# A change to a kernel

A Trainium2 kernel in Tile. Each change is traced through the code before it is run; then its result is given, and at the end why.

## The inputs

From the reference program:

~~~python
D_MODEL = 1024
BATCH = 1
SEQ = 1024
DEPTH = 2
HEAD_DIM = 64
ROPE_THETA = 10000.0
Q_BLOCK = 128
NORM_EPS = 1e-6
NEG_INF = -1e30
BIG = 1e30
NSA_HEADS = 8
NSA_GROUPS = 2
NSA_HPG = NSA_HEADS // NSA_GROUPS
CMP_BLOCK = 32
CMP_STRIDE = 16
SEL_BLOCK = 64
SEL_TOPK = 16
WINDOW = 512
NSA_Q_CHUNK = 64
DIFF_HEADS = 4
DIFF_VDIM = 2 * HEAD_DIM
SB_HEADS = D_MODEL // HEAD_DIM
SB_WIDTH = SB_HEADS * HEAD_DIM
FFN_HIDDEN = -(-(8 * D_MODEL) // (3 * 256)) * 256
NSA_Q_W = NSA_HEADS * HEAD_DIM
NSA_KV_W = NSA_GROUPS * HEAD_DIM
NSA_GATE_W = 3 * NSA_HEADS
DIFF_QK_W = DIFF_HEADS * 2 * HEAD_DIM
DIFF_V_W = DIFF_HEADS * DIFF_VDIM
EVEN_SIZES = (NSA_Q_W, NSA_KV_W, NSA_KV_W, NSA_KV_W, NSA_KV_W, NSA_KV_W, NSA_KV_W,
              NSA_GATE_W, DIFF_QK_W, DIFF_QK_W, DIFF_V_W)
EVEN_IN = sum(EVEN_SIZES)
EVEN_OUT = NSA_HEADS * HEAD_DIM + DIFF_HEADS * DIFF_VDIM
N_EVEN = (DEPTH + 1) // 2
N_ODD = DEPTH // 2
kernel_name = "nsa_diff_stickbreaking_hybrid"
def setup_inputs(seed: int = 0) -> dict:
    key = jax.random.key(seed)
    ks = jax.random.split(key, 24)
    d = D_MODEL
    return {
        "x": _nrm(ks[0], (BATCH, SEQ, d), 1.0),
        "norm_mix": 1.0 + _nrm(ks[1], (DEPTH, d), 0.02),
        "norm_ffn": 1.0 + _nrm(ks[2], (DEPTH, d), 0.02),
        "norm_final": 1.0 + _nrm(ks[3], (d,), 0.02),
        "even_w_in": _nrm(ks[4], (N_EVEN, d, EVEN_IN), d ** -0.5),
        "even_w_out": _nrm(ks[5], (N_EVEN, EVEN_OUT, d), EVEN_OUT ** -0.5),
        "cmp_pos_k": _nrm(ks[6], (N_EVEN, CMP_BLOCK, HEAD_DIM), 0.3),
        "cmp_w_k": _nrm(ks[7], (N_EVEN, CMP_BLOCK * HEAD_DIM, HEAD_DIM), (CMP_BLOCK * HEAD_DIM) ** -0.5),
        "cmp_pos_v": _nrm(ks[8], (N_EVEN, CMP_BLOCK, HEAD_DIM), 0.3),
        "cmp_w_v": _nrm(ks[9], (N_EVEN, CMP_BLOCK * HEAD_DIM, HEAD_DIM), (CMP_BLOCK * HEAD_DIM) ** -0.5),
        "diff_lq1": _nrm(ks[10], (N_EVEN, HEAD_DIM), 0.1),
        "diff_lk1": _nrm(ks[11], (N_EVEN, HEAD_DIM), 0.1),
        "diff_lq2": _nrm(ks[12], (N_EVEN, HEAD_DIM), 0.1),
        "diff_lk2": _nrm(ks[13], (N_EVEN, HEAD_DIM), 0.1),
        "diff_subln": 1.0 + _nrm(ks[14], (N_EVEN, DIFF_VDIM), 0.02),
        "odd_w_in": _nrm(ks[15], (N_ODD, d, 3 * SB_WIDTH), d ** -0.5),
        "odd_w_out": _nrm(ks[16], (N_ODD, SB_WIDTH, d), SB_WIDTH ** -0.5),
        "ffn_w_gate": _nrm(ks[17], (DEPTH, d, FFN_HIDDEN), d ** -0.5),
        "ffn_w_up": _nrm(ks[18], (DEPTH, d, FFN_HIDDEN), d ** -0.5),
        "ffn_w_down": _nrm(ks[19], (DEPTH, FFN_HIDDEN, d), FFN_HIDDEN ** -0.5),
    }
def setup_inputs(seed=0):
    import zlib
    import numpy as np
    out = dict(_drawn_inputs(seed))
    spreads = {}
    factors = {'norm_ffn': 3.044,
     'norm_final': 3.002,
     'cmp_pos_k': 8.0,
     'diff_lq1': 8.0,
     'diff_subln': 4.751}
    for name, (base, spread) in spreads.items():
        noise = np.random.default_rng([zlib.crc32(name.encode()), seed]).standard_normal(out[name].shape)
        drawn = base * np.exp(spread * noise) if base else spread * noise
        out[name] = __import__('jax').numpy.asarray(drawn.astype(out[name].dtype))
    for name, factor in factors.items():
        out[name] = (out[name] * factor).astype(out[name].dtype)
    return out
~~~

## The kernel

This version passes the check below. Parts that the changes do not touch are left out, as marked.

~~~python
import math
from contextlib import ExitStack
import numpy as np
import concourse.bass as bass
import concourse.tile as tile
from concourse import mybir
from concourse.masks import make_identity
from concourse._compat import with_exitstack
F32 = mybir.dt.float32
F32R = mybir.dt.float32r
BF16 = mybir.dt.bfloat16
AF = mybir.ActivationFunctionType
ALU = mybir.AluOpType
AX = mybir.AxisListType
PSUM = bass.MemoryType.PSUM
DRAM = bass.MemoryType.DRAM
S = 1024
D = 1024
NT = S // 128
KT = D // 128
FH = 2816
HT = FH // 128
KE = 6
NE = 1024
EPS = 1e-6
NEG = -1e30
PAIRED = (0, 4, 1, 5, 2, 6, 3, 7)
LAM_INIT = 0.8 - 0.6 * math.exp(-0.3 * 0)
SCALE = 64 ** -0.5
# ... lines 30 to 32 left out
def trunk(ctx: ExitStack, tc: tile.TileContext, x, norm_mix, norm_ffn, norm_final,
# ... lines 34 to 39 left out
    cp = ctx.enter_context(tc.tile_pool(name="cp", bufs=1))
    hp = ctx.enter_context(tc.tile_pool(name="hp", bufs=1))
    wp = ctx.enter_context(tc.tile_pool(name="wp", bufs=3))
    ps = ctx.enter_context(tc.tile_pool(name="ps", bufs=2, space=PSUM))
    dp = ctx.enter_context(tc.tile_pool(name="dp", bufs=1, space=DRAM))
    def pool(name, bufs):
        return tc.tile_pool(name=name, bufs=bufs, reuse_waits="tile")
    def ps_s(name):
        return ps.tile([128, 2, 512], F32, name=name, tag="s", bufs=2)
    def ps_t(name):
        return ps.tile([128, 512], F32, name=name, tag="t", bufs=3)
    def ps_o(name):
        return ps.tile([128, 512], F32, name=name, tag="o", bufs=1)
    def ps_pj(name):
        return ps.tile([128, 512], F32, name=name, tag="t", bufs=3)
    def ps_s0(name):
        return ps_s(name)[:, 0, :]
    lone = (ps_s0, ps_o, ps_s0)
    ident = cp.tile([128, 128], F32, name="ident")
    make_identity(nc, ident)
    ident_r = cp.tile([128, 128], F32R, name="ident_r")
    nc.vector.tensor_copy(ident_r, ident)
    ident_b = cp.tile([128, 128], BF16, name="ident_b")
    nc.vector.tensor_copy(ident_b, ident)
    zero = cp.tile([128, 128], F32, name="zero")
    nc.vector.memset(zero, 0.0)
    def mask_tile(name, pattern, base, cmul, op, shape):
        m = cp.tile(shape, BF16, name=name)
        nc.gpsimd.memset(m, 0.0)
        nc.gpsimd.affine_select(m, m, pattern=pattern, compare_op=op, fill=NEG,
                                base=base, channel_multiplier=cmul)
        return m
# ... lines 72 to 74 left out
    def load_w(src, row0, nkt, segs, name, lo_eng=None, wpool=None):
        n = sum(w for _, w in segs)
        kpu = min(nkt, 1024 // n)
        units = []
        for k0 in range(0, nkt, kpu):
            kn = min(kpu, nkt - k0)
            raw = wp.tile([128, 1024], F32, name=f"{name}r{k0}", tag="raw", bufs=3)
            rv = raw[:, :kn * n].rearrange("p (k n) -> p k n", n=n)
            c = 0
            for off, w in segs:
                nc.sync.dma_start(
                    rv[:, :, c:c + w],
                    src[row0 + k0 * 128:row0 + (k0 + kn) * 128, off:off + w]
                    .rearrange("(k p) n -> p k n", p=128))
                c += w
            hi = (wpool or wp).tile([128, 1024], F32R, name=f"{name}h{k0}", tag="whi")
            lo = (wpool or wp).tile([128, 1024], F32R, name=f"{name}l{k0}", tag="wlo")
            nc.gpsimd.tensor_scalar(hi[:, :kn * n], raw[:, :kn * n], 1.0, 1.0,
                                    op0=ALU.mult, op1=ALU.mult)
            (lo_eng or nc.vector).tensor_tensor(lo[:, :kn * n], raw[:, :kn * n],
                                    hi[:, :kn * n].bitcast(F32), op=ALU.subtract)
            units.append((hi, lo))
        def at(kt):
            hi, lo = units[kt // kpu]
            j = (kt % kpu) * n
            return hi[:, j:j + n], lo[:, j:j + n]
        return at
    def mm3(o, a, b, start, stop, onto=False):
        nc.tensor.matmul(o, a[0], b[0], start=start, stop=False, skip_group_check=onto)
        nc.tensor.matmul(o, a[0], b[1], start=False, stop=False, skip_group_check=onto)
        nc.tensor.matmul(o, a[1], b[0], start=False, stop=stop, skip_group_check=onto)
    def unit8(name, b, f, hl):
        return hp.tile([128, 4, 512], F32R, name=name, tag=f"h{b}{f}{hl}")
    def new_hf(name, f):
        return tuple([unit8(f"{name}{hl}{f}{b}", b, f, hl) for b in range(2)] for hl in "hl")
    def new_h(name):
        return [new_hf(name, f) for f in range(2)]
    def h_tok(h, kt, tt):
        hi, lo = h[tt // 4]
        c = (tt % 4) * 128
        return hi[kt // 4][:, kt % 4, c:c + 128], lo[kt // 4][:, kt % 4, c:c + 128]
    def h_half(h, kt, f):
        return h[f][0][kt // 4][:, kt % 4, :], h[f][1][kt // 4][:, kt % 4, :]
    def alt(pf, i):
        return pf[i % len(pf)] if pf else None
    def proj_tok(h, tt, w, n, name, p=None):
        o = ps_pj(name) if p is None else p(name)
        for kt in range(KT):
            mm3(o[:, :n], h_tok(h, kt, tt), w(kt), kt == 0, kt == KT - 1)
        return o
    zc = cp.tile([128, 1], F32, name="zc")
    nc.vector.memset(zc, 0.0)
    mhalf = cp.tile([128, 1], F32, name="mhalf")
    nc.vector.memset(mhalf, -0.5)
    def rstd_of(sp, ss, n, name):
        v = sp.tile([128, 1], F32, name=f"{name}v", tag="rsv", bufs=4)
        nc.vector.tensor_scalar(v, ss, 1.0 / n, EPS, op0=ALU.mult, op1=ALU.add)
        r = sp.tile([128, 1], F32, name=f"{name}r", tag="rsr", bufs=4)
        nc.gpsimd.tensor_tensor(r, v, mhalf, op=ALU.pow)
        return r
    def load_gain(sp, row, name, tag="gain", bufs=1):
        g = sp.tile([128, D], F32, name=name, tag=tag, bufs=bufs)
        nc.sync.dma_start(g, row.partition_broadcast(128))
        return g
    def norm_tile(sp, xt, gain, name, tag="ny", bufs=2):
        y = sp.tile([128, D], F32, name=f"{name}y", tag=tag, bufs=bufs)
        ss = sp.tile([128, 1], F32, name=f"{name}ss", tag="nss", bufs=4)
        nc.scalar.activation(y, xt, AF.Square, accum_out=ss)
        r = rstd_of(sp, ss, D, name)
        nc.vector.scalar_tensor_tensor(y, xt, r, gain, op0=ALU.mult, op1=ALU.mult)
        return y
    def put_h(h, y, tt, name):
        for b in range(2):
            t = ps_t(f"{name}t{b}")
            tv = t.rearrange("p (k c) -> p k c", c=128)
            for k in range(4):
                nc.tensor.transpose(tv[:, k, :], y[:, (b * 4 + k) * 128:(b * 4 + k + 1) * 128], ident)
            hi, lo = h[tt // 4]
            c = (tt % 4) * 128
            hs = hi[b][:, :, c:c + 128]
            nc.scalar.copy(hs, tv)
            nc.vector.tensor_tensor(lo[b][:, :, c:c + 128], tv, hs.bitcast(F32), op=ALU.subtract)
# ... lines 157 to 173 left out
    def like(p, sv, c0, nk):
        v = p[:, c0:c0 + nk]
        return v if len(sv.shape) == 2 else v.rearrange("p (b n) -> p b n", b=2)
    def softmax(sm, sv, pv, name, clamp=False):
        nmx = sm.tile([128, 1], F32, name=f"{name}m", tag="nmx", bufs=8)
# ... lines 179 to 182 left out
        rs = sm.tile([128, 1], F32, name=f"{name}s", tag="rs", bufs=8)
# ... lines 184 to 186 left out
        r = sm.tile([128, 1], F32, name=f"{name}r", tag="rr", bufs=8)
        nc.vector.reciprocal(r, rs)
        return rs, r
    def run_segments(segs):
        pend = []
        def push(u):
            pend.append(u)
            for st in range(4):
                for d in range(min(len(pend), 6)):
                    v = pend[-1 - d]
                    if v and v[st] and v[4][st] == d:
                        v[st]()
        for units, fills, n, skip, *spread in segs:
            work = list(fills)
            taken = 0
            def step():
                while work:
                    try:
                        next(work[0])
                        return True
                    except StopIteration:
                        work.pop(0)
                return False
            for i, u in enumerate(units):
                push(u)
                want = -(-(spread or [n])[0] * (i + 1 - skip) // max(1, len(units) - skip))
# ... lines 213 to 218 left out
    oT_d = dp.tile([KT, 128, S], F32, name="oT_d")
    x1_d = dp.tile([S, D], F32, name="x1_d")
    def even_attention(op):
# ... lines 222 to 226 left out
        sub = ap.tile([128, 128], F32, name="sub", bufs=1)
        nlam = ap.tile([128, 1], F32, name="nlam", bufs=1)
        h = new_h("ha")
        with pool("na", 2) as np_:
            for tt in range(NT):
                xt = np_.tile([128, D], F32, name=f"xa{tt}", tag="xa", bufs=3)
# ... lines 233 to 237 left out
        rope = a0.tile([128, NT, 160], F32, name="rope", bufs=1)
        nc.sync.dma_start(rope, rope_tab.rearrange("(t p) c -> p t c", p=128))
        gates = a0.tile([128, NT, 24], F32, name="gates", bufs=1)
        m_cmp = a0.tile([128, NT, 128], BF16, name="m_cmp", bufs=1)
        nc.gpsimd.memset(m_cmp, 0.0)
        nc.gpsimd.affine_select(m_cmp, m_cmp, pattern=[[128, NT], [-16, 128]],
                                compare_op=ALU.is_ge, fill=NEG, base=-31, channel_multiplier=1)
        w_in = even_w_in[0]
        def rope_on(src, n, tt, dst, name, scaled=False):
            nh = n // 64
            t1 = a0.tile([128, 256], F32, name=f"{name}t1", tag="rt1", bufs=1)
            t2 = a0.tile([128, 256], F32, name=f"{name}t2", tag="rt2", bufs=1)
# ... lines 250 to 258 left out
            nc.vector.tensor_tensor(
                t2[:, :n].rearrange("p (h t d) -> p h t d", t=2, d=32),
                src.rearrange("p (h t d) -> p h t d", t=2, d=32)[:, :, ::-1, :],
                ssn.rearrange("p h (t d) -> p h t d", t=2), op=ALU.mult)
            nc.gpsimd.tensor_tensor(dst, t1[:, :n], t2[:, :n], op=ALU.add)
        def q_chunk(c0, name, done, pf=None):
            w = load_w(w_in, 0, KT, [(c0, 256)], name, nc.gpsimd)
            q = ap.tile([128, NT, 256], F32, name=f"{name}qn", tag="qn", bufs=2)
            done(q)
            for tt in range(NT):
                o = proj_tok(h, tt, w, 256, f"{name}o{tt}", alt(pf, tt))
                rope_on(o[:, :256], 256, tt, q[:, tt, :], f"{name}_{tt}", True)
                yield
        def kv_chunk(segs, name, split_v, done, pf=None):
            w = load_w(w_in, 0, KT, segs, name, nc.gpsimd)
            ks = [ak.tile([128, S], F32R, name=f"{name}k{i}", tag="K", bufs=4) for i in range(2)]
            if split_v:
                vs = [av.tile([128, NT, 128], F32R, name=f"{name}v{i}", tag="V", bufs=4) for i in range(2)]
            else:
                vs = av.tile([128, NT, 128], F32, name=f"{name}v", tag="V", bufs=4)
            done((ks, vs))
            khls = []
            def k_stack(tt):
                t = ps_t(f"{name}kt{tt}").bitcast(F32R)
                for i in range(2):
                    nc.tensor.transpose(t[:, i * 128:(i + 1) * 128],
                                        khls[tt][:, i].rearrange("p a d -> p (a d)"), ident_r)
                for i in range(2):
                    nc.scalar.copy(ks[i][:, tt * 128:(tt + 1) * 128], t[:, i * 128:(i + 1) * 128].bitcast(F32))
            for tt in range(NT):
                o = proj_tok(h, tt, w, 256, f"{name}o{tt}", alt(pf, tt))
                kr = a0.tile([128, 128], F32, name=f"{name}kr{tt}", tag="kr")
                rope_on(o[:, :128], 128, tt, kr, f"{name}_{tt}")
                khl = a0.tile([128, 2, 2, 64], F32R, name=f"{name}khl{tt}", tag="khl", bufs=3)
# ... lines 293 to 310 left out
        kcst = a0.tile([128, 2, 192], F32R, name="kcst", bufs=1)
        vcst = a0.tile([128, 2, 128], F32R, name="vcst", bufs=1)
# ... lines 313 to 315 left out
        def compress():
            with pool("cm", 1) as cm:
                wk = cm.tile([128, 16, 64], F32, name="wk")
                wv = cm.tile([128, 16, 64], F32, name="wv")
                nc.sync.dma_start(wk, cmp_w_k[0].rearrange("(j p) c -> p j c", p=128))
                nc.sync.dma_start(wv, cmp_w_v[0].rearrange("(j p) c -> p j c", p=128))
                pos = cm.tile([16, 2, 128], F32, name="pos")
                nc.sync.dma_start(pos[:, 0, :], cmp_pos_k[0].rearrange("(j o) d -> j (o d)", o=2))
                nc.sync.dma_start(pos[:, 1, :], cmp_pos_v[0].rearrange("(j o) d -> j (o d)", o=2))
                posT = cm.tile([128, 2, 16], F32, name="posT")
# ... lines 326 to 330 left out
                nat = ap.tile([128, NT, 256], F32, name="cnat", tag="qn", bufs=2)
# ... lines 332 to 336 left out
                lam4 = cm.tile([128, 4, 64], F32, name="lam4", bufs=1)
                for i, a in enumerate((diff_lq1, diff_lk1, diff_lq2, diff_lk2)):
                    nc.sync.dma_start(lam4[:, i, :], a[0].partition_broadcast(128))
                lamp = cm.tile([128, 2, 64], F32, name="lamp", bufs=1)
                nc.vector.tensor_tensor(lamp, lam4[:, 0::2, :], lam4[:, 1::2, :], op=ALU.mult)
                lam2 = cm.tile([128, 2], F32, name="lam2", bufs=1)
# ... lines 343 to 348 left out
                for i, wc in enumerate((wk, wv)):
                    a2 = cm.tile([128, 2, S], F32, name=f"a2{i}", tag="a2")
# ... lines 351 to 360 left out
                    xx = cm.tile([128, 16, 2, 64], F32, name=f"xx{i}")
# ... lines 362 to 376 left out
                    else:
                        vt = cm.tile([64, 128], F32, name="vcT")
# ... lines 379 to 385 left out
        def q_stack(q, qb, p, name):
# ... lines 387 to 389 left out
            qh = ap.tile([128, 2, 2, 64], F32R, name=f"{name}qh", tag="qh", bufs=2)
            ql = ap.tile([128, 2, 2, 64], F32R, name=f"{name}ql", tag="ql", bufs=2)
# ... lines 392 to 398 left out
            st = ap.tile([128, 2, 2, 128], F32R, name=f"{name}qs", tag="qs", bufs=2)
            nc.scalar.copy(st, t.bitcast(F32).rearrange("p (i j c) -> p i j c", i=2, j=2))
            return [(st[:, i, 0, :], st[:, i, 1, :]) for i in range(2)]
        def pv2(o, ptiles, blocks, first, last, name):
            ap = at_
            n = len(blocks)
            for b in range(0, n, 2):
# ... lines 406 to 412 left out
                ph = ap.tile([128, 512], F32R, name=f"{name}ph{b}", tag="pth", bufs=3)
                pl = ap.tile([128, 512], F32R, name=f"{name}pl{b}", tag="ptl", bufs=3)
# ... lines 415 to 421 left out
        def nsa_units(g, q, ks, vs, kw, vw):
            ap = at_
            def unit(qb, p, box, sel):
# ... lines 425 to 429 left out
                def s0():
                    if not sel:
                        box["qs"] = q_stack(q(), qb, p, nm)
                def s1():
                    qs = box["qs"]
                    kst = (ks if sel else kw)()
                    for i in range(2):
# ... lines 437 to 448 left out
                        pt = ap.tile([128, S], F32, name=f"{nm}p{i}", tag="P", bufs=6)
# ... lines 450 to 458 left out
                def s2():
# ... lines 460 to 466 left out
                    if sel:
                        tmp = ap.tile([64, 256], F32, name=f"{nm}ot", tag="otmp", bufs=1)
                        nc.scalar.copy(tmp, o[64:128, :])
                        os_ = ap.tile([128, 128], F32, name=f"{nm}os", tag="ost", bufs=2)
# ... lines 471 to 482 left out
        def diff_units(hd, q, k, v):
            ap = at_
            def unit(qb):
# ... lines 486 to 488 left out
                def s0():
                    box["qs"] = q_stack(q(), qb, hd % 2, nm)
                def s1():
                    qs = box["qs"]
                    pts, sums, recs = [], [], []
                    for m in range(2):
# ... lines 495 to 498 left out
                        pt = ap.tile([128, S], F32, name=f"{nm}p{m}", tag="P", bufs=6)
# ... lines 500 to 503 left out
                    c2 = sm.tile([128, 1], F32, name=f"{nm}c2", tag="c2")
# ... lines 505 to 508 left out
                def s2():
                    p0, vv = box["p"], v()
                    o = ps_o(f"{nm}o")[:, :128]
                    for b in range(0, qb + 1, 4):
# ... lines 513 to 517 left out
                        pt = ap.tile([128, 512], F32, name=f"{nm}pT{b}", tag="pth", bufs=3)
# ... lines 519 to 522 left out
                    on = ap.tile([128, 128], F32, name=f"{nm}on", tag="on")
                    nc.scalar.copy(on, o)
                    ss = sm.tile([128, 1], F32, name=f"{nm}ss", tag="dss")
                    sq = ap.tile([128, 128], F32, name=f"{nm}sq", tag="dsq")
                    nc.scalar.activation(sq, on, AF.Square, scale=box["r"], accum_out=ss)
                    rst = rstd_of(sm, ss, 128, nm)
                    c1 = sm.tile([128, 1], F32, name=f"{nm}c1", tag="c1")
# ... lines 530 to 532 left out
                def s3():
                    t = ps_t(f"{nm}ot")
                    nc.tensor.transpose(t[:, :128], box["on"], ident)
                    if hd == 3:
                        op.put_last(t[:, :128], slice(0, 128), qb * 128, 128)
                        return
                    os_ = ap.tile([128, 128], F32, name=f"{nm}os", tag="ost", bufs=2)
                    nc.scalar.copy(os_, t[:, :128])
                    nc.sync.dma_start(oT_d[4 + hd, :, qb * 128:(qb + 1) * 128], os_)
# ... lines 542 to 546 left out
        def fill_q(key, c0, pf=None):
            return q_chunk(c0, key, lambda v: st.__setitem__(key, v), pf)
        def fill_kv(key, segs, split_v, pf=None):
            return kv_chunk(segs, key, split_v, lambda v: st.__setitem__(key, v), pf)
        def fill_d(hd):
            return fill_kv(f"dk{hd}", [(DK0 + hd * 128, 128), (DV0 + hd * 128, 128)], False)
        def nsa(g):
            return nsa_units(g, lambda: st[f"q{g}"], lambda: st["ks"][0][g], lambda: st["ks"][1][g],
                             lambda: st["kw"][0][g], lambda: st["kw"][1][g])
        def diff(hd):
            return diff_units(hd, lambda: st[f"dq{hd // 2 * 2}"], lambda: st[f"dk{hd}"][0],
                              lambda: st[f"dk{hd}"][1])
        xr = []
        def stage(j):
            if not xr:
                xr.append(ap.tile([128, NT, 256], F32, name="xr", tag="qn", bufs=2))
            return xr[0][:, j % NT, :]
        early = op.early(fill_d(3), 4, stage)
        run_segments([
            ([], [fill_kv("ks", [(KS0, 256)], True, lone), fill_kv("kw", [(KW0, 256)], True, lone),
# ... lines 567 to 574 left out
    class OutProj:
        def __init__(self, o_dram, w_src, res, part, name):
            self.o, self.w, self.res, self.part, self.name, self.h = o_dram, w_src, res, part, name, [None, None]
        def half(self, f):
            if self.h[f] is None:
                self.h[f] = new_hf(self.name, f)
            return self.h[f]
        def put_last(self, src, pr, c0, n):
            hi, lo = self.half(c0 // 512)
            c = c0 % 512
            hs = hi[1][pr, 3, c:c + n]
            nc.scalar.copy(hs, src)
            nc.vector.tensor_tensor(lo[1][pr, 3, c:c + n], src, hs.bitcast(F32), op=ALU.subtract)
        def load(self, f, k0, kn):
            hi, lo = self.half(f)
            for k in range(k0, k0 + kn, 2):
                n = min(2, k0 + kn - k)
                raw = wp.tile([128, 2, 512], F32, name=f"{self.name}r{f}{k}", tag="raw", bufs=3)[:, :n, :]
                nc.sync.dma_start(raw, self.o[k:k + n, :, f * 512:(f + 1) * 512].rearrange("k p c -> p k c"))
                hs = hi[k // 4][:, k % 4:k % 4 + n, :]
                nc.gpsimd.tensor_scalar(hs, raw, 1.0, 1.0, op0=ALU.mult, op1=ALU.mult)
                nc.vector.tensor_tensor(lo[k // 4][:, k % 4:k % 4 + n, :], raw, hs.bitcast(F32),
                                        op=ALU.subtract)
        def early(self, chunk, n0, stage):
            for _ in range(n0):
                next(chunk)
                yield
            name = self.name
            pieces = [(0, k) for k in range(0, KE, 2)]
            for _ in chunk:
                if pieces:
                    f, k = pieces.pop(0)
                    self.load(f, k, min(2, KE - k))
                yield
            for f, k in pieces:
                self.load(f, k, min(2, KE - k))
            pieces = [(1, k) for k in range(0, KE, 2)]
            for c in range(NE // 256):
                w = load_w(self.w, 0, KE, [(c * 256, 256)], f"{name}w{c}")
                for tt in range(NT):
                    if pieces:
                        f, k = pieces.pop(0)
                        self.load(f, k, min(2, KE - k))
                    rows, cols = slice(tt * 128, (tt + 1) * 128), slice(c * 256, (c + 1) * 256)
                    xr = stage(c * NT + tt)
                    nc.sync.dma_start(xr, self.res[rows, cols])
                    o = ps_pj(f"{name}o{c}{tt}")
                    for kt in range(KE):
                        mm3(o[:, :256], h_tok(self.h, kt, tt), w(kt), kt == 0, kt == KE - 1)
                    nc.vector.tensor_tensor(xr, o[:, :256], xr, op=ALU.add)
                    nc.sync.dma_start(self.part[rows, cols], xr)
                    yield
        def rest(self):
            for f in range(2):
                self.load(f, KE, KT - 1 - KE)
                yield
        def late(self, xs):
            h, name = self.h, self.name
            for tt in PAIRED:
                rows = slice(tt * 128, (tt + 1) * 128)
                if NE < D:
                    nc.sync.dma_start(xs[tt][:, NE:], self.res[rows, NE:])
                nc.sync.dma_start(xs[tt][:, :NE], self.part[rows, :NE])
            if NE < D:
                w0 = load_w(self.w, 0, KT, [(NE, D - NE)], f"{name}w3")
            ws = [load_w(self.w, KE * 128, KT - KE, [(c * 512, min(512, NE - c * 512))], f"{name}x{c}")
                  for c in range(2)]
            for tt in PAIRED:
                if NE < D:
                    o = proj_tok(h, tt, w0, D - NE, f"{name}p{tt}", ps_pj)
                    xv = xs[tt][:, NE:]
                    nc.vector.tensor_tensor(xv, o[:, :D - NE], xv, op=ALU.add)
                s = ps_s(f"{name}q{tt}")
                for b in range(2):
                    n = min(512, NE - b * 512)
                    for kt in range(KE, KT):
                        mm3(s[:, b, :n], h_tok(h, kt, tt), ws[b](kt - KE), kt == KE, kt == KT - 1)
                    xv = xs[tt][:, b * 512:b * 512 + n]
                    nc.vector.tensor_tensor(xv, s[:, b, :n], xv, op=ALU.add)
    xm_d = dp.tile([S, D], F32, name="xm_d")
    t_d = [dp.tile([4, 128, HT // 2, 512], F32, name=f"t_d{i}") for i in range(2)]
    GROUPS = ((0, 6), (6, HT // 2))
    LEFT = ("a11", "a12", "a22", "s1", "s2", "s3", "s4")
    act_d = {(k, g): dp.tile([4, 128, k1 - k0, 128], F32, name=f"act_d{k}{g}")
             for k in LEFT for g, (k0, k1) in enumerate(GROUPS)}
    def round_to(eng, dst, src):
        if eng is nc.scalar:
            nc.scalar.copy(dst, src)
        else:
            eng.tensor_scalar(dst, src, 1.0, 1.0, op0=ALU.mult, op1=ALU.mult)
    def rest_of(eng, dst, src, hi):
        eng.tensor_tensor(dst, src, hi.bitcast(F32), op=ALU.subtract)
    def ffn(layer, op, name, last):
        with pool(f"{name}fq", 1) as fq:
            h = {}
            def block(key, f=None, b=None):
                h[key] = [unit8(f"{name}{key}{hl}", b, f, hl) if f is not None else
                          fq.tile([128, 4, 512], F32R, name=f"{name}{key}{hl}", tag=f"q{key}{hl}") for hl in "hl"]
# ... lines 673 to 679 left out
            with pool(f"{name}fx", 1) as fx:
                ffn_prep(layer, op, name, fx, h)
            with pool(f"{name}fp", 2) as fp:
                for p in range(HT // 2):
                    gate_up(layer, p, name, fp, h)
                down(layer, name, fq, fp, last)
    def ffn_prep(layer, op, name, fx, h):
        xs = {tt: fx.tile([128, D], F32, name=f"{name}x{tt}") for tt in PAIRED}
        op.late(xs)
        gain = load_gain(fx, norm_ffn[layer], f"{name}g")
        for j in range(4):
            c = slice(j * 128, (j + 1) * 128)
            tv = {}
            for i, tt in enumerate((j, j + 4)):
                nc.sync.dma_start(xm_d[tt * 128:(tt + 1) * 128, :], xs[tt])
                y = norm_tile(fx, xs[tt], gain, f"{name}n{tt}")
                for b in range(2):
                    t = (ps_o if i and b else ps_t)(f"{name}p{tt}{b}")
                    tv[b, i] = t.rearrange("p (k c) -> p k c", c=128)
                    for k in range(4):
                        nc.tensor.transpose(tv[b, i][:, k, :], y[:, (b * 4 + k) * 128:(b * 4 + k + 1) * 128], ident)
            def split(key, src, hi_eng, lo_eng):
                hi, lo = (v[:, :, c] for v in h[key])
                round_to(hi_eng, hi, src)
                rest_of(lo_eng, lo, src, hi)
            split("b11", tv[0, 0], nc.scalar, nc.vector)
            split("b21", tv[1, 0], nc.scalar, nc.vector)
            b12 = fx.tile([128, 4, 128], F32, name=f"{name}b12{j}", tag="b12", bufs=2)
            nc.scalar.copy(b12, tv[0, 1])
            ts = {k: fx.tile([128, 4, 128], F32, name=f"{name}{k}{j}", tag=k, bufs=2) for k in ("t1", "t2", "t3", "t4")}
            nc.vector.tensor_tensor(ts["t1"], b12, tv[0, 0], op=ALU.subtract)
            nc.vector.tensor_tensor(ts["t2"], tv[1, 1], ts["t1"], op=ALU.subtract)
            nc.vector.tensor_tensor(ts["t3"], tv[1, 1], b12, op=ALU.subtract)
            nc.vector.tensor_tensor(ts["t4"], tv[1, 0], ts["t2"], op=ALU.subtract)
            split("b22", tv[1, 1], nc.scalar, nc.vector)
            for k in ("t2", "t3", "t1", "t4"):
                split(k, ts[k], nc.scalar, nc.vector if j == 3 else nc.gpsimd)
    def gate_up(layer, p, name, fp, h):
        def weights(src, nm):
            raw = []
            for b in range(2):
                r = wp.tile([128, 1024], F32, name=f"{nm}r{b}", tag="raw", bufs=3).rearrange("p (k n) -> p k n", n=256)
                nc.sync.dma_start(r, src[b * 512:(b + 1) * 512, p * 256:(p + 1) * 256].rearrange("(k p) n -> p k n", p=128))
                raw.append(r)
            a11, a21, a12, a22 = (raw[b][:, :, i * 128:(i + 1) * 128] for b in range(2) for i in range(2))
            w = {}
            hl = fp.tile([128, 2, 4, 128], F32R, name=f"{nm}a", tag="wa", bufs=2)
            hl = [hl[:, i] for i in range(2)]
            round_to(nc.scalar, hl[0], a11)
            rest_of(nc.vector, hl[1], a11, hl[0])
            w["a11"] = [(hl[0][:, k, :], hl[1][:, k, :]) for k in range(4)]
            def two(keys, src, wpool, tag, hi_eng, bufs):
                hi, lo = (wpool.tile([128, 1024], F32R, name=f"{nm}{keys[0]}{x}", tag=tag + t, bufs=bufs)
                          .rearrange("p (k n) -> p k n", n=256) for x, t in (("h", "hi"), ("l", "lo")))
                round_to(hi_eng, hi, src)
                rest_of(nc.vector, lo, src, hi)
                for i, key in enumerate(keys):
                    cs = slice(i * 128, (i + 1) * 128)
                    w[key] = [(hi[:, k, cs], lo[:, k, cs]) for k in range(4)]
            two(("a12", "a22"), raw[1], wp, "w", nc.scalar, 3)
            u1, u2 = (fp.tile([128, 4, 256], F32, name=f"{nm}u{i}", tag="wu", bufs=2) for i in range(2))
            s2, s3, s1, s4 = u1[:, :, 0:128], u1[:, :, 128:256], u2[:, :, 0:128], u2[:, :, 128:256]
            nc.vector.tensor_tensor(s1, a21, a22, op=ALU.add)
            nc.vector.tensor_tensor(s2, s1, a11, op=ALU.subtract)
            nc.vector.tensor_tensor(s3, a11, a21, op=ALU.subtract)
            two(("s2", "s3"), u1, fp, "vw", nc.scalar, 3)
            nc.vector.tensor_tensor(s4, a12, s2, op=ALU.subtract)
            two(("s1", "s4"), u2, fp, "vw", nc.scalar, 3)
            return w
        def product(src, nm):
            w = weights(src, nm)
            a, c, b = ps_s(f"{nm}oa")[:, 0, :], ps_t(f"{nm}oc"), ps_t(f"{nm}ob")
            ea = fp.tile([128, 2, 512], F32, name=f"{nm}ea", tag="ea", bufs=3)
            e = {k: fp.tile([128, 512], F32, name=f"{nm}e{k}", tag=f"e{k}", bufs=n) for k, n in ((4, 3), (7, 1))}
            e[1], e[2] = ea[:, 0], ea[:, 1]
            def times(o, left, right, start):
                for k in range(4):
                    r = tuple(v[:, k, :] for v in h[right])
                    mm3(o, w[left][k], r, start and k == 0, k == 3, not start)
            times(a, "a11", "b11", True)
            nc.scalar.copy(e[1], a)
            times(c, "a12", "b21", True)
            nc.vector.tensor_tensor(e[1], c, e[1], op=ALU.add)
            times(a, "s2", "t2", False)
            nc.scalar.copy(e[2], a)
            times(b, "s3", "t3", True)
            nc.scalar.copy(e[7], b)
            times(a, "s1", "t1", False)
            nc.vector.tensor_tensor(e[4], a, e[7], op=ALU.add)
            times(b, "a22", "t4", False)
            nc.vector.tensor_tensor(e[2], b, e[2], op=ALU.add)
            times(a, "s4", "b22", False)
            return [e[1], a, e[2], e[4]]
        g = product(ffn_w_gate[layer], f"{name}g{p}")
        u = product(ffn_w_up[layer], f"{name}u{p}")
        def store(key, v):
            q = p // 6
            nc.sync.dma_start(act_d[key, q][:, :, p - q * 6, :].rearrange("t p c -> p t c"),
                              v.rearrange("p (t c) -> p t c", c=128))
        ec, ed = (fp.tile([128, 2, 512], F32, name=f"{name}{x}{p}", tag=x, bufs=1) for x in ("ec", "ed"))
# ... lines 780 to 787 left out
        s1, s2, s4 = ec[:, 1], ed[:, 0], ed[:, 1]
        nc.vector.tensor_tensor(s1, av["a21"], av["a22"], op=ALU.add)
        store("s1", s1)
        nc.vector.tensor_tensor(s2, s1, av["a11"], op=ALU.subtract)
# ... lines 792 to 796 left out
        for c in range(2):
            r = wp.tile([128, 1024], F32, name=f"{name}t{p}{c}", tag="raw", bufs=3).rearrange("p (j n) -> p j n", n=256)
            for i in range(2):
                rows = slice((2 * p + i) * 128, (2 * p + i + 1) * 128)
                nc.sync.dma_start(r[:, 2 * i:2 * i + 2, :], ffn_w_down[layer][rows, :]
                                  .rearrange("k (j n) -> k j n", j=2)[:, :, c * 256:(c + 1) * 256])
            b11, b12, b21, b22 = (r[:, i, :] for i in range(4))
# ... lines 804 to 806 left out
            nc.vector.tensor_tensor(b21, b21, b22, op=ALU.subtract)
            nc.sync.dma_start(t_d[layer][:, :, p, c * 256:(c + 1) * 256].rearrange("t k n -> k t n"), r)
    def down(layer, name, fq, fp, last):
        nk = HT // 2
        w_down = ffn_w_down[layer].rearrange("(q i k) n -> i k q n", i=2, k=128)
        c = {}
        plan = (("a11", (0, 0), ((0, 0), (0, 1), (1, 0), (1, 1))),
# ... lines 814 to 820 left out
        def weights(m):
            right = plan[m][1]
            w[m] = []
            for u in range(0, nk, 2):
                if u % 4 == 0:
                    i = u // 4
                    if m % 2:
                        hl = [unit8(f"{name}d{m}{i}{x}", (1, 1, 0)[i], (1, 0, 1)[i], x) for x in "hl"]
                    else:
                        hl = [fq.tile([128, 4, 512], F32R, name=f"{name}d{m}{i}{x}", tag=f"q{('b21', 't3', 't1')[i]}{x}")
                              for x in "hl"]
                n = min(2, nk - u)
                raw = wp.tile([128, 1024], F32, name=f"{name}dr{m}{u}", tag="raw", bufs=3)[:, :n * 512]
                raw = raw.rearrange("p (k n) -> p k n", n=512)
                if isinstance(right, tuple):
                    bi, bj = right
                    nc.sync.dma_start(raw, w_down[bi][:, u:u + n, bj * 512:(bj + 1) * 512])
                else:
                    nc.sync.dma_start(raw, t_d[layer][right, :, u:u + n, :])
                hi, lo = (v[:, u % 4:u % 4 + n, :] for v in hl)
                round_to(nc.scalar, hi, raw)
                rest_of(nc.vector, lo, raw, hi)
                w[m].append((u, (hi, lo)))
                yield
        def weight(m, k):
            hi, lo = w[m][k // 2][1]
            return hi[:, k % 2, :], lo[:, k % 2, :]
        def load_act(s):
            m, t = divmod(s, 4)
            whole = s % 2 and m < 6
            if whole:
                both = [hp.tile([128, nk, 128], F32R, name=f"{name}a{s}{x}", tag=f"h00{x}") for x in "hl"]
            out_ = []
            for g, (k0, k1) in enumerate(GROUPS):
                raw = fp.tile([128, 1024], F32, name=f"{name}ar{s}{g}", tag="wu", bufs=2)[:, :(k1 - k0) * 128]
                raw = raw.rearrange("p (k c) -> p k c", c=128)
                nc.sync.dma_start(raw, act_d[plan[m][0], g][t])
                hi, lo = [v[:, k0:k1, :] for v in both] if whole else \
                    [fp.tile([128, k1 - k0, 128], F32R, name=f"{name}a{s}{g}{x}", tag=f"vw{x}", bufs=3) for x in ("hi", "lo")]
# ... lines 860 to 863 left out
        prep = weights(0)
        next(prep)
        acts = load_act(0)
        for _ in prep:
# ... lines 868 to 870 left out
        for m, (_, _, into) in enumerate(plan):
            prep = weights(m + 1) if m < 6 else iter(())
            for t in range(4):
                if m == 0:
                    for tt in (t, t + 4):
                        where, tag = home.get(tt, (fp, "ea"))
                        c[tt] = where.tile([128, D], F32, name=f"{name}c{tt}", tag=tag, bufs=1 if tag in ("ec", "ed") else 3)
# ... lines 878 to 883 left out
                for f, j in into:
                    cv = c[f * 4 + t][:, j * 512:(j + 1) * 512]
                    nc.vector.tensor_tensor(cv, o, cv, op=ALU.add)
                for _ in range(2 if t < 2 else 1):
                    next(prep, None)
                if m >= 5:
                    done((m - 5) * 4 + t, c[(m - 5) * 4 + t])
# ... lines 891 to 895 left out
    o2T_d = dp.tile([KT, 128, S], F32, name="o2T_d")
    x2_d = dp.tile([S, D], F32, name="x2_d")
    x3_d = dp.tile([S, D], F32, name="x3_d")
    def sb_attention(h, op):
        w_in = odd_w_in[0]
        with pool("sv", 2) as sv_, pool("sq", 2) as sq, pool("sa", 2) as sa:
            vbox, qbox = {}, {}
            def v_chunk(i, pf=None):
                w = load_w(w_in, 0, KT, [(2 * D + i * 256, 256)], f"sv{i}", nc.gpsimd)
                vs = [sv_.tile([128, NT, 2, 128], F32R, name=f"sv{i}{j}", tag="V", bufs=3) for j in range(2)]
                vbox[2 * i], vbox[2 * i + 1] = vs
                for tt in range(NT):
                    o = proj_tok(h, tt, w, 256, f"svo{i}{tt}", alt(pf, tt))
                    for j in range(2):
                        src = o[:, j * 128:(j + 1) * 128].rearrange("p (h d) -> p h d", d=64)
                        nc.scalar.copy(vs[j][:, tt, :, 0:64], src)
                        nc.vector.tensor_tensor(vs[j][:, tt, :, 64:128], src,
                                                vs[j][:, tt, :, 0:64].bitcast(F32), op=ALU.subtract)
                    yield
            def qk_chunk(i, pf=None, by_half=False):
                qc = sq.tile([128, 2, S], F32R, name=f"qc{i}", tag="qc", bufs=2)
                kst = [sq.tile([128, S], F32R, name=f"ks{i}{hh}", tag="kst", bufs=4) for hh in range(2)]
# ... lines 918 to 921 left out
                for j, f in order:
                    if j not in ws:
                        ws[j] = load_w(w_in, 0, KT, [(j * D + i * 128, 128)], f"sqk{i}{j}", nc.gpsimd)
                    w = ws[j]
                    o = (alt(pf, f) or ps_pj)(f"sqo{i}{j}{f}")
                    for kt in range(KT):
                        mm3(o, w(kt), h_half(h, kt, f), kt == 0, kt == KT - 1)
                        if kt == 3:
                            yield
                    sl = slice(f * 512, (f + 1) * 512)
                    if j == 0:
# ... lines 933 to 936 left out
                    else:
                        kc = sa.tile([128, 2, 512], F32R, name=f"kc{i}{f}", tag="kc", bufs=1)
                        nc.scalar.copy(kc[:, 0, :], o)
                        nc.vector.tensor_tensor(kc[:, 1, :], o, kc[:, 0, :].bitcast(F32), op=ALU.subtract)
                        for hh in range(2):
                            for q in range(2):
                                nc.sync.dma_start(kst[hh][q * 64:(q + 1) * 64, sl].bitcast(F32),
                                                  kc[hh * 64:(hh + 1) * 64, q, :].bitcast(F32))
                    yield
            def unit(i, hh, c):
                nm = f"b{i}{hh}{c}"
                pts = []
                def s0():
                    qst = sa.tile([128, 2, 256], F32R, name=f"{nm}qs", tag="qs", bufs=3)
                    for r in range(2):
                        nc.sync.dma_start(qst[r * 64:(r + 1) * 64].bitcast(F32),
                                          qbox[i][0][hh * 64:(hh + 1) * 64, :, c * 256:(c + 1) * 256].bitcast(F32))
                    pts.append(qst)
                def s1():
                    qst = pts.pop()
                    kst = qbox[i][1][hh]
                    for qb in (2 * c, 2 * c + 1):
# ... lines 959 to 962 left out
                        e = sa.tile([128, (c + 1) * 256], F32, name=f"{nm}e{qb}", tag=f"E{c}", bufs=2)
                        m = sa.tile([128, (c + 1) * 256], F32, name=f"{nm}m{qb}", tag=f"M{c}", bufs=1)
# ... lines 965 to 971 left out
                def s2():
# ... lines 973 to 975 left out
                    for b in range(0, nb, 2):
# ... lines 977 to 986 left out
                        ph = sa.tile([128, 512], F32R, name=f"{nm}ph{b}", tag="pth", bufs=3)
                        pl = sa.tile([128, 512], F32R, name=f"{nm}pl{b}", tag="ptl", bufs=3)
                        nc.scalar.copy(ph[:, :w], t[:, :w])
                        nc.vector.tensor_tensor(pl[:, :w], t[:, :w], ph[:, :w].bitcast(F32), op=ALU.subtract)
                        if lastb:
                            pd = sa.tile([128, 128], F32, name=f"{nm}pd{b}", tag="ptd", bufs=1)
# ... lines 993 to 1000 left out
                    tmp = sa.tile([128, 256], F32, name=f"{nm}ot", tag="otmp")
# ... lines 1002 to 1011 left out
            def stage(j):
                if not xr:
                    xr.append(sa.tile([128, 4, 256], F32, name="xr", tag="kc", bufs=1))
                return xr[0][:, j % 4, :]
# ... lines 1016 to 1031 left out
    def norm_in_place(fd, x, gain, name):
        junk = fd.tile([128, D], BF16, name=f"{name}y", tag="e4", bufs=3)
        ss = fd.tile([128, 1], F32, name=f"{name}ss", tag="nss", bufs=4)
        nc.scalar.activation(junk, x, AF.Square, accum_out=ss)
        r = rstd_of(fd, ss, D, name)
        nc.vector.scalar_tensor_tensor(x, x, r, gain, op0=ALU.mult, op1=ALU.mult)
    def mid(fd):
        gain = load_gain(fd, norm_mix[1], "gainC", "wa", 2)
        def done(tt, x):
            nc.sync.dma_start(x2_d[tt * 128:(tt + 1) * 128, :], x)
            norm_in_place(fd, x, gain, f"nc{tt}")
        def put(tt, y):
            if not hbox:
                hbox.append(new_h("hc"))
            put_h(hbox[0], y, tt, f"pc{tt}")
        return done, put
    def fin(fd):
        gain = load_gain(fd, norm_final, "gainF", "wa", 2)
        def done(tt, x):
            norm_in_place(fd, x, gain, f"nf{tt}")
            nc.sync.dma_start(out_d[tt * 128:(tt + 1) * 128, :], x)
        return done, lambda tt, y: None
# ... lines 1054 to 1057 left out
_INS = ["x", "norm_mix", "norm_ffn", "norm_final", "even_w_in", "even_w_out",
# ... lines 1059 to 1061 left out
def _rope_table():
    inv = (1.0 / (np.float32(10000.0) ** (np.arange(0, 64, 2, dtype=np.float32) / np.float32(64)))).astype(np.float32)
    ang = np.arange(S, dtype=np.float32)[:, None] * inv[None, :]
    c, s = np.cos(ang), np.sin(ang)
    return np.ascontiguousarray(np.concatenate([c, -s, s, -s * np.float32(SCALE), s * np.float32(SCALE)], axis=1).astype(np.float32))
def kernel(**inputs):
# ... lines 1068 to 1071 left out
    for name in _INS:
        a = np.ascontiguousarray(inputs[name])
        arrays[f"in_{name}_dram"] = a
        args.append(nc.dram_tensor(f"in_{name}_dram", a.shape, mybir.dt.from_np(a.dtype), kind="ExternalInput").ap())
    a = _rope_table()
    arrays["in_rope_dram"] = a
    args.append(nc.dram_tensor("in_rope_dram", a.shape, mybir.dt.from_np(a.dtype), kind="ExternalInput").ap())
    args.append(nc.dram_tensor("out_0_dram", (1, S, D), F32, kind="ExternalOutput").ap())
# ... lines 1080 to 1084 left out
~~~

## The check

Each version is built for the chip and then run in the instruction-level simulator with its race detector on. The run must end, and the outputs must be finite and agree with the reference within bounds. A version can fail by a data race, a semaphore race, a deadlock, NaN or inf, wrong values, a read of memory that it has not written, or a refusal by the build. The simulator fills memory that was never written with NaN and refuses most reads of bytes that still belong to an earlier tile. Tile gives a tile its slot at its first write; tiles of one tag take their slots in the order in which the code first writes them, while other ready work may be reordered; a deadlock over slots is found when the kernel is built. The race detector takes semaphore waits and drains, with what follows from them, as order. Queue order serves between TensorE's matmuls and transposes, except in the row-tile case below; on another engine it does not order a compute instruction's write after an earlier compute instruction's read, whatever the distance. It also counts as data races, when nothing orders them, two engines on one PSUM bank and 32-partition quadrant, reads included; two matmuls from different row tiles of one tiling mode into one bank and quadrant; and two Pool instructions in which different Q7 cores both read or both write the same 16 partitions, the cores being counted from each operand's start partition. A wait on an engine's compute instruction covers its earlier compute instructions. Most reads of SBUF or PSUM bytes last written under another tensor's name are refused, padding included.

## Change 1, to the kernel above

~~~diff
--- before.py
+++ after.py
@@ -217,7 +217,7 @@
         for _ in range(5):
             push(None)
     oT_d = dp.tile([KT, 128, S], F32, name="oT_d")
-    x1_d = dp.tile([S, D], F32, name="x1_d")
+    x1_d = [dp.tile([128, D], F32, name=f"x1_d{i}") for i in range(NT)]
     def even_attention(op):
         a0 = ctxA.enter_context(pool("a0", 2))
         ak = ctxA.enter_context(pool("ak", 2))
@@ -611,18 +611,18 @@
             pieces = [(1, k) for k in range(0, KE, 2)]
             for c in range(NE // 256):
                 w = load_w(self.w, 0, KE, [(c * 256, 256)], f"{name}w{c}")
-                for tt in range(NT):
+                for i, tt in enumerate(PAIRED if c else range(NT)):
                     if pieces:
                         f, k = pieces.pop(0)
                         self.load(f, k, min(2, KE - k))
                     rows, cols = slice(tt * 128, (tt + 1) * 128), slice(c * 256, (c + 1) * 256)
-                    xr = stage(c * NT + tt)
+                    xr = stage(c * NT + i)
                     nc.sync.dma_start(xr, self.res[rows, cols])
                     o = ps_pj(f"{name}o{c}{tt}")
                     for kt in range(KE):
                         mm3(o[:, :256], h_tok(self.h, kt, tt), w(kt), kt == 0, kt == KE - 1)
                     nc.vector.tensor_tensor(xr, o[:, :256], xr, op=ALU.add)
-                    nc.sync.dma_start(self.part[rows, cols], xr)
+                    nc.sync.dma_start(self.part[tt][:, cols], xr)
                     yield
         def rest(self):
             for f in range(2):
@@ -634,7 +634,7 @@
                 rows = slice(tt * 128, (tt + 1) * 128)
                 if NE < D:
                     nc.sync.dma_start(xs[tt][:, NE:], self.res[rows, NE:])
-                nc.sync.dma_start(xs[tt][:, :NE], self.part[rows, :NE])
+                nc.sync.dma_start(xs[tt][:, :NE], self.part[tt][:, :NE])
             if NE < D:
                 w0 = load_w(self.w, 0, KT, [(NE, D - NE)], f"{name}w3")
             ws = [load_w(self.w, KE * 128, KT - KE, [(c * 512, min(512, NE - c * 512))], f"{name}x{c}")
@@ -649,8 +649,8 @@
                     n = min(512, NE - b * 512)
                     for kt in range(KE, KT):
                         mm3(s[:, b, :n], h_tok(h, kt, tt), ws[b](kt - KE), kt == KE, kt == KT - 1)
-                    xv = xs[tt][:, b * 512:b * 512 + n]
-                    nc.vector.tensor_tensor(xv, s[:, b, :n], xv, op=ALU.add)
+                xv = xs[tt][:, :NE]
+                nc.vector.tensor_tensor(xv, s.rearrange("p b n -> p (b n)")[:, :NE], xv, op=ALU.add)
     xm_d = dp.tile([S, D], F32, name="xm_d")
     t_d = [dp.tile([4, 128, HT // 2, 512], F32, name=f"t_d{i}") for i in range(2)]
     GROUPS = ((0, 6), (6, HT // 2))
@@ -713,7 +713,7 @@
             nc.vector.tensor_tensor(ts["t4"], tv[1, 0], ts["t2"], op=ALU.subtract)
             split("b22", tv[1, 1], nc.scalar, nc.vector)
             for k in ("t2", "t3", "t1", "t4"):
-                split(k, ts[k], nc.scalar, nc.vector if j == 3 else nc.gpsimd)
+                split(k, ts[k], nc.scalar, nc.vector if j > 1 else nc.gpsimd)
     def gate_up(layer, p, name, fp, h):
         def weights(src, nm):
             raw = []
@@ -748,7 +748,7 @@
             return w
         def product(src, nm):
             w = weights(src, nm)
-            a, c, b = ps_s(f"{nm}oa")[:, 0, :], ps_t(f"{nm}oc"), ps_t(f"{nm}ob")
+            a, c = ps_s(f"{nm}oa")[:, 0, :], ps_t(f"{nm}oc")
             ea = fp.tile([128, 2, 512], F32, name=f"{nm}ea", tag="ea", bufs=3)
             e = {k: fp.tile([128, 512], F32, name=f"{nm}e{k}", tag=f"e{k}", bufs=n) for k, n in ((4, 3), (7, 1))}
             e[1], e[2] = ea[:, 0], ea[:, 1]
@@ -760,6 +760,8 @@
             nc.scalar.copy(e[1], a)
             times(c, "a12", "b21", True)
             nc.vector.tensor_tensor(e[1], c, e[1], op=ALU.add)
+            yield
+            b = ps_t(f"{nm}ob")
             times(a, "s2", "t2", False)
             nc.scalar.copy(e[2], a)
             times(b, "s3", "t3", True)
@@ -769,9 +771,16 @@
             times(b, "a22", "t4", False)
             nc.vector.tensor_tensor(e[2], b, e[2], op=ALU.add)
             times(a, "s4", "b22", False)
-            return [e[1], a, e[2], e[4]]
-        g = product(ffn_w_gate[layer], f"{name}g{p}")
-        u = product(ffn_w_up[layer], f"{name}u{p}")
+            yield [e[1], a, e[2], e[4]]
+        g, u = product(ffn_w_gate[layer], f"{name}g{p}"), product(ffn_w_up[layer], f"{name}u{p}")
+        next(g)
+        if p:
+            g = next(g)
+            next(u)
+        else:
+            next(u)
+            g = next(g)
+        u = next(u)
         def store(key, v):
             q = p // 6
             nc.sync.dma_start(act_d[key, q][:, :, p - q * 6, :].rearrange("t p c -> p t c"),
@@ -895,7 +904,7 @@
         put(7, c[7])
     o2T_d = dp.tile([KT, 128, S], F32, name="o2T_d")
     x2_d = dp.tile([S, D], F32, name="x2_d")
-    x3_d = dp.tile([S, D], F32, name="x3_d")
+    x3_d = [dp.tile([128, D], F32, name=f"x3_d{i}") for i in range(NT)]
     def sb_attention(h, op):
         w_in = odd_w_in[0]
         with pool("sv", 2) as sv_, pool("sq", 2) as sq, pool("sa", 2) as sa:
~~~

### Trace

1. The hunks, in order.
 - `x1_d` becomes eight DRAM tiles [128, D], named `x1_d0` to `x1_d7`.
 - `early` walks `PAIRED` for c ≥ 1, indexes `stage` by position i, and stores to `self.part[tt][:, cols]`.
 - `late` loads from `self.part[tt][:, :NE]`.
 - `late` replaces two adds of 512 columns by one of 1024 over both banks of the "s" tile.
 - `ffn_prep` moves four low splits at j = 2 from Pool to VectorE.
 - `product` becomes a generator, with `b` made after the first `yield`. At p = 0 the gate and up halves interleave. Tags "t", "s", "whi", "wlo", "vwhi", "vwlo" and "ea" see a new order of accesses.
 - `x3_d` becomes eight tiles.

2. DRAM indices. Before, `self.part[rows, cols]` named rows tt*128 to tt*128+127. Now tile tt is [128, 1024] and `[:, cols]` gives [128, 256], the shape of `xr`. For tt = 0, c = 0 it is columns 0:256; for tt = 7, c = 3, columns 768:1024. `late` reads `[:, :1024]`, which needs all four c for that tt. `PAIRED` = (0, 4, 1, 5, 2, 6, 3, 7) is a permutation of 0..7, so each tile gets its four pieces. The names differ by index, in the same style as `t_d`. The lines that construct `OutProj` are left out; the printed class uses `part` only at the two changed places. Tile tracks the DMA write and the later read of each tile, so the load follows the four stores.

3. Does `PAIRED` reach tokens whose half is not loaded? The second half is loaded by `pieces = [(1, k) for k in range(0, KE, 2)]`, three pieces, at the first three trips of c = 0. That pass keeps `range(NT)`: tt = 0, 1 and 2 load k = 0, 2 and 4, and tt = 4 is the first reader of half 1. For c = 1 the second trip is tt = 4, with everything already loaded.

4. Staging slots. `stage(c * NT + i)` gives slot i in the even layer (`j % NT`) and i % 4 in the odd (`j % 4`). At c = 1, i = 1, tt = 4 the slot is 1. Its load, the add and the store all use that same `xr` object, and rows come from tt. A reuse of the slot overwrites bytes that an earlier store reads; Tile records that as a write after a read and puts a wait on the DMA. Position-based slots keep the reuse distance at 8 or 4 trips.

5. The merged add in `late`. `s` is [128, 2, 512] fp32, 4 KiB per partition, two adjacent banks; "p b n -> p (b n)" is contiguous, 1024 elements. Both `b` trips write their 512 columns with NE = 1024, so nothing unwritten is read. `xv` is [128, 1024] of `xs[tt]`, loaded whole. The Trainium skill's PSUM page allows VectorE one PSUM tensor input; the second input is in SBUF, so that holds. Its advanced-details page says that trn2 reads several PSUM banks with one instruction. Does TensorE touch either bank meanwhile? The next `tt` takes the other "s" slot, and the one after waits for this read. The add is dedented to the `for tt` level, one per tt, and it sits after both b trips.

6. The split at j = 2. `rest_of(lo_eng, lo, src, hi)` has `ts[k]` and `h[key]` blocks in SBUF, legal on VectorE. Its writer of `hi` is ScalarE's `round_to`, a cross-engine dependency that Tile waits on.

7. Generator semantics. The first `next` runs to the bare `yield`; the second returns the list. For p = 0: g first half, u first half, g's list, u's list. For p = 1 to 10: g whole, then u whole, which is the old emission order except that `b`'s tile() call moves, and slots go by first write anyway. `w`, `e`, `a` and `c` are locals of each generator, so u does not disturb g's. Later lines receive `g` and `u` as lists of four; the consuming lines 780 to 787 are left out, but the list has the same members.

8. PSUM slots at p = 0. Tag "t" has three slots, first written in the order c_g, c_u, b_g, b_u. c_g takes the first free slot, c_u and b_g the next ones, and b_u the one c_g leaves. c_g is released after the VectorE add into e[1], which depends only on g's first half. Tag "s" has two: a_g and a_u, both held until the end, as before. Each accumulation region has its own bank: u's `start` matmul into a_u clears only that bank's bits, so a_g, which goes on with start=False after u's first half, keeps its partial sum. The readers `nc.scalar.copy(e[2], a)` and the add to e[4] are ordered with later matmuls onto the same bank by Tile.

9. Is there a slot deadlock? Each `weights` makes two "vwhi"/"vwlo" pairs, four at p = 0 with three slots. u's fourth pair (s1, s4) is now emitted before g's second half, while it needs the slot of g's first pair (s2, s3), whose last readers are `times(a, "s2", ...)` and `times(b, "s3", ...)` of g's second half, later in the code. That would be a cycle only if those matmuls needed something behind u's fourth pair.

10. Following the needs of those matmuls: a_g is copied to e[1] after g's a11 product; b_g needs a "t" slot whose earlier writers are c_g and c_u. c_u needs u's a12 weights (tags "whi"/"wlo", three slots) and b21 from the prep. a_u needs u's "wa", second of two. The copy to e[7] takes its only slot, with g first; e[4] has three. "ea" has three, for g and u. None waits on u's fourth pair. The blocked write is ScalarE's `round_to`; other ready work may be scheduled ahead of it, g's copies included, so g's matmuls issue, the slot frees, and u's pair is written. u's second half then follows.

11. Other tags in that window. "wu" has two: u's u1 and u2 follow the splits of g's, which need only g's two "vw" pairs and those fit. u's u2 stays held until the fourth pair is written, and no g instruction needs a "wu" slot after that. "raw" has three: u's two tiles are freed by splits and sums that do not wait on "vw", since s4 goes into u2. e[7] of u comes after g's add into e[4], in code order.

12. Weighing. No unwritten read, bank conflict, illegal operand or wrong index was found. The riskiest new access is u's fourth "vw" pair at p = 0; it closes because `times(a, "s2", "t2", False)` and `times(b, "s3", "t3", True)` of g depend on nothing behind it. What remains is the left-out construction of `OutProj`, and the scheduler having to pass the blocked write. The forecast is a pass.

Verdict before the run: it passes the check (chance of passing: 85 in 100).

### Result

The version passed the check.

## Why change 1 passed

A near version read memory that it had not written, or went out of bounds:

~~~text
RuntimeError: Attempt to read data for sbuf tensor oah11_10143 (id: 2048) accessed memory that's potentially conflicting with
  - hah11_157 (line 107, id: 22)
~~~

From that version to this one:

~~~diff
--- before.py
+++ after.py
@@ -612,5 +612,5 @@
             for c in range(NE // 256):
                 w = load_w(self.w, 0, KE, [(c * 256, 256)], f"{name}w{c}")
-                for i, tt in enumerate(PAIRED):
+                for i, tt in enumerate(PAIRED if c else range(NT)):
                     if pieces:
                         f, k = pieces.pop(0)
~~~

The easiest break is the new trip order in `early`. It pops one piece of `pieces = [(1, k) for k in range(0, KE, 2)]` per trip, so kt = 0 to 5 of half 1, all that `early` reads of it, are in only from the third trip on. This version keeps `range(NT)` at c = 0 through `for i, tt in enumerate(PAIRED if c else range(NT)):`, so tt = 0, 1, 2 load k = 0, 2, 4, and the first reader of half 1 is tt = 4, on the fifth trip.

In the near version, `PAIRED` at c = 0 makes tt = 4 the second trip. Only (1, 0) and (1, 2) are loaded, both into block 0 by `k // 4`. `h_tok` for kt = 4 and 5 then reads `hi[kt // 4]`, block 1 of half 1. By `f"{name}{hl}{f}{b}"` that is `oah11`, the tensor in the message. Its slot, shared through the tag `h{b}{f}{hl}`, still held `hah11`.

The rule, that most reads of bytes still belonging to an earlier tile are refused, comes from the check and the message; the load order comes from the code.

The other open risk was u's fourth "vw" pair at p = 0. The matmuls that free its slot need nothing behind that pair, and the build found no cycle.

The trace in hindsight. The forecast was right. Step 3 decided it: pieces k = 0, 2, 4 at tt = 0, 1, 2, then tt = 4 as the first reader of half 1. Step 12 names the "vw" pair as the riskiest access; the near version shows that the order step 3 closed was the one that fails, though step 3 had already settled it. Step 2 rested on the left-out construction of `OutProj`, step 7 on the left-out lines that consume `g` and `u`, and step 10 on the scheduler passing a blocked write. The pass settles all three for the build and the simulator; nothing was run on a chip.

To carry over. When a change reorders a loop that also loads its operands piece by piece, list which pieces are in by each trip and compare them with the blocks which that trip's index reads.
